# A change to a kernel

A Trainium2 kernel in raw Bass. Each change is traced through the code before it is run; then its result is given, and at the end why.

## The inputs

From the reference program:

~~~python
D_MODEL = 1024
BATCH = 1
SEQ = 512
DEPTH = 1
D_MIX = D_MODEL
D_HG = D_MIX // 2
HG_HEAD_DIM = 128
HG_HEADS = D_HG // HG_HEAD_DIM
D_RG = D_MIX - D_HG
RG_BLOCKS = 8
RG_BLOCK_DIM = D_RG // RG_BLOCKS
RG_CONV_W = 4
RG_CONV_LEFT = RG_CONV_W // 2
RG_C = 8.0
D_FF = 2816
CHUNK = 64
EPS = 1e-6
N_MOD = 9
IN_COLS = 5 * D_HG + 2 * D_RG
kernel_name = "hymba_hgrn2_rglru_macaron_adaln"
~~~

The reference program's inputs, by name, type and shape:

~~~text
x: float32 [1, 512, 1024]
c: float32 [1, 1024]
w_ada: float32 [1, 1024, 9216]
b_ada: float32 [1, 9216]
ffn1_norm: float32 [1, 1024]
ffn1_w1: float32 [1, 1024, 2816]
ffn1_w3: float32 [1, 1024, 2816]
ffn1_w2: float32 [1, 2816, 1024]
mix_norm: float32 [1, 1024]
w_in: float32 [1, 1024, 3584]
hg_lb_fwd: float32 [2, 512]
hg_lb_bwd: float32 [2, 512]
hg_out_norm: float32 [1, 128]
rg_conv_w: float32 [1, 4, 512]
rg_conv_b: float32 [1, 512]
rg_wa_fwd: float32 [1, 8, 64, 64]
rg_ba_fwd: float32 [1, 512]
rg_wx_fwd: float32 [1, 8, 64, 64]
rg_bx_fwd: float32 [1, 512]
rg_lam_fwd: float32 [1, 512]
rg_wa_bwd: float32 [1, 8, 64, 64]
rg_ba_bwd: float32 [1, 512]
rg_wx_bwd: float32 [1, 8, 64, 64]
rg_bx_bwd: float32 [1, 512]
rg_lam_bwd: float32 [1, 512]
w_out: float32 [1, 1024, 1024]
ffn2_norm: float32 [1, 1024]
ffn2_w1: float32 [1, 1024, 2816]
ffn2_w3: float32 [1, 1024, 2816]
ffn2_w2: float32 [1, 2816, 1024]
final_norm: float32 [1024]
~~~

## The kernel

This version passes the check below. Parts that the changes do not touch are left out, as marked.

~~~python
from contextlib import ExitStack
import numpy as np
import concourse.bass as bass
from concourse import mybir
F32 = mybir.dt.float32
F32R = mybir.dt.float32r
U8 = mybir.dt.uint8
ALU = mybir.AluOpType
ACT = mybir.ActivationFunctionType
P = 128
T = 512
D = 1024
FF = 2816
KD = D // P
KF = FF // P
TC = T // P
HEADS = 4
RT = 4
N_MOD = 9
EPS = 1e-6
UNIT = KD * P
# ... lines 22 to 29 left out
N_UNITS = U_FFN2 + 3 * KF
# ... lines 31 to 33 left out
           + [(w, 3) for w in "qfb"] + [("gate", 2), ("gate", 3)])
EVACS = [sum(w != "v" for w, _ in Z_UNITS[:m + 1]) for m in range(len(Z_UNITS))]
TANH_MIN = -1.0 + 2.0 ** -24
OUT_BLOCKS = ([(k, o) for k in range(6) for o in range(4)] + [(k, o) for k in range(5) for o in (4, 5)]
# ... lines 38 to 43 stand in the diff
_at = 0
for _name, _n in (("c", 8), ("b_ada", 72), ("norm0", 8), ("norm1", 8), ("norm2", 8), ("norm3", 8),
                  ("lb", 16), ("hg_norm", 1), ("conv_w", 16), ("conv_b", 4), ("ba", 8), ("bx", 8), ("lam", 8)):
    VEC[_name] = _at
    _at += _n
N_VEC = _at
def build(nc, xt, wu, wada, vecs_in, bd_in, consts_in, out):
    with ExitStack() as ctx:
        place = [nc.sbuf_base + (-nc.sbuf_base) % 64]
        def at(name, shape, dt, offset):
            n = int(np.prod(shape[1:])) * (1 if dt == U8 else 4)
            return nc.alloc_sbuf_tensor_at(name, shape, dt, offset=offset), offset + (n + 63) // 64 * 64
# ... lines 56 to 58 left out
        def sem(name):
            return ctx.enter_context(nc.semaphore(name))
        x = sb("x", [P, KD, T])
        h_at = place[0]
        hhi = sb("hhi", [P, KD, T], F32R)
        hlo = sb("hlo", [P, KD, T], F32R)
        raw = sb("raw", [P, 2, UNIT])
        whi = sb("whi", [P, 2, UNIT], F32R)
        wlo = sb("wlo", [P, 2, UNIT], F32R)
        vecs = sb("vecs", [P, N_VEC])
        ident = sb("ident", [P, P])
        ones = sb("ones", [P, P])
        epst = sb("epst", [P, 1])
        cs = sb("cs", [P, KD])
        mods = sb("mods", [P, N_MOD * KD])
        scale = sb("scale", [P, 3 * KD])
# ... lines 75 to 78 left out
        tmp = sb("tmp", [P, 2, T])
        small = sb("small", [P, 136])
        sp4, nsp4 = small[:, 0:8], small[:, 8:16]
        lbm, omh = small[:, 16:24], small[:, 24:32]
        nomh, omk = small[:, 120:128], small[:, 128:136]
# ... lines 84 to 94 stand in the diff
        outt, _ = at("outt", [P, KD, T], F32, arena)
        yhi, _ = at("yhi", [P, KD, T], F32R, h_at)
        ylo, _ = at("ylo", [P, KD, T], F32R, h_at + KD * T * 4)
        off = arena
        vn, off = at("vn", [P, TC, T], F32, off)
        pt, off = at("pt", [P, TC * TC, P], F32, off)
        w3, off = at("w3", [P, 2, 3, T], F32, off)
        cum, off = at("cum", [P, 2, 2, T], F32, off)
        dif, off = at("dif", [P, 2, 2, T], F32, off)
        dec, off = at("dec", [P, 2, 2, T], F32, off)
        qk, off = at("qk", [P, 2, 2, T], F32, off)
        lg, off = at("lg", [P, 2 * 517], F32, off)
        far, off = at("far", [P, 4, P], F32, off)
        tot, off = at("tot", [P, 2, TC], F32, off)
        etot, off = at("etot", [P, 2, 2, TC], F32, off)
        lgend, off = at("lgend", [P, TC], F32, off)
        masks, off = at("masks", [P, 7, P], U8, off)
        resets, off = at("resets", [P, T], F32, off)
        osb, osq = tmp[:, 0, :], tmp[:, 1, :]
        sg, off = at("sg", [P, HEADS, T], F32, off)
        xc, off = at("xc", [P, RT, T], F32, off)
        rxp, off = at("rxp", [P, RT, T + 4], F32, off)
        hr, _ = at("hr", [P, RT, T], F32, off - RT * (T + 4) * 4)
        gg, _ = at("gg", [P, RT, T], F32, off)
        ra, off = at("ra", [P, RT, T], F32, off)
        on, _ = at("on", [P, HEADS, T], F32, off)
        rt, off = at("rt", [P, RT, T], F32, off)
        ri, off = at("ri", [P, RT, T], F32, off)
        mask_f = dif[:].rearrange("p a l t -> p (a l t)")[:, 0:7 * P]
        a2 = tmp
        bd, off = at("bd", [P, 4, RT, P], F32, off)
# ... lines 126 to 137 stand in the diff
        ones_set, cs_done, small_done = sem("ones_set"), sem("cs_done"), sem("small_done")
        ada_added, mod_summed, mod_ready = sem("ada_added"), sem("mod_summed"), sem("mod_ready")
        cols_ready = sem("cols_ready")
        sq_done, sq_added, sq_used = sem("sq_done"), sem("sq_added"), sem("sq_used")
        rms_done, rinv_done = sem("rms_done"), sem("rinv_done")
        diag_done, rb_done, htmp_done = sem("diag_done"), sem("rb_done"), sem("htmp_done")
        hhi_done, hlo_done = sem("hhi_done"), sem("hlo_done")
        zq_done, gelu_done = sem("zq_done"), sem("gelu_done")
        silu_done, gate_prod, ghi_done, glo_done = sem("silu_done"), sem("gate_prod"), sem("ghi_done"), sem("glo_done")
        x_ready, out_ready, stored = sem("x_ready"), sem("out_ready"), sem("stored")
# ... lines 148 to 161 left out
        def vec(name, i=0, n=1):
            return vecs[:, VEC[name] + i:VEC[name] + i + n]
        def mod(name, i=0, n=1):
            m = MODS.index(name) * KD + i
            return mods[:, m:m + n]
        SHIFT = ("sh1", "sh2", "sh3")
        STEPS = 4 + len(LEVELS)
# ... lines 169 to 179 left out
            g = STEPS * h + s - n
            return (g // STEPS, g % STEPS) if g >= 0 else None
        block = ctx.enter_context(nc.Block())
        @block.sync
# ... lines 184 to 201 stand in the diff
                                  ).then_inc(raw_loaded[s], 16)
            for d in range(KD):
                sp_.wait_ge(out_ready, d + 1)
                sp_.dma_start(out[d * P:(d + 1) * P, :], outt[:, d, :]).then_inc(stored, 16)
            sp_.wait_ge(stored, 16 * KD)
        @block.gpsimd
        def _(pool):
            def add_squares(n, part):
                if part == 0:
                    pool.wait_ge(sq_done, KD * n + 4)
                    nc.gpsimd.tensor_tensor(sq[:, 0:2, :], sq[:, 0:2, :], sq[:, 2:4, :], ALU.add).then_inc(sq_added, 1)
                    pool.wait_ge(sq_added, 4 * n + 1)
                    nc.gpsimd.tensor_tensor(sq[:, 0, :], sq[:, 0, :], sq[:, 1, :], ALU.add).then_inc(sq_added, 1)
                else:
                    pool.wait_ge(sq_done, KD * n + 6)
                    nc.gpsimd.tensor_tensor(sq[:, 0, :], sq[:, 0, :], sq[:, 1, :], ALU.add).then_inc(sq_added, 1)
# ... lines 218 to 236 stand in the diff
            add_squares(1, 1)
            pool.wait_ge(unit_used, U_MIX)
            pool.wait_ge(sq_used, 3 * 2)
            pool.dma_start(bd[:], bd_in).then_inc(mix_loaded, 16)
            pool.dma_start(mask_f, consts_in[:, P + T:P + T + 7 * P]).then_inc(mix_loaded, 16)
            pool.dma_start(resets[:], consts_in[:, P:P + T]).then_inc(mix_loaded, 16)
# ... lines 243 to 251 left out
            for h in range(HEADS):
# ... lines 253 to 260 left out
                for i, hw in enumerate(LEVELS):
# ... lines 262 to 268 left out
                    nc.gpsimd.tensor_tensor(d5[:, :, :, 0, :], ref, c5[:, :, :, 0, :],
                                            ALU.subtract).then_inc(dif_done, 1)
# ... lines 271 to 274 left out
                    square_a(1, 3)
            for n in (2, 3):
                add_squares(n, 0)
                add_squares(n, 1)
# ... lines 279 to 285 stand in the diff
            def hi_u(u):
# ... lines 287 to 319 stand in the diff
            def ffn_up(n):
                for fp in range(2):
                    up_step(n, fp, fp, 0)
                nc.scalar.preload_act_table(ACT.Silu)
                with act.Fori(1, KF // 2) as i:
                    for fp in range(2):
                        up_step(n, 2 * i + fp, fp, i)
# ... lines 327 to 332 stand in the diff
                    hi_u(u + 2)
                    if half:
                        for d in range(4):
                            square(norm, d)
                    with act.Fori(0, (PAIR_UNITS if half else HALF_UNITS - 1) // 2) as i:
# ... lines 338 to 340 left out
                for d in range(4, KD):
                    if d < 7:
                        hi_u(u + PAIR_UNITS + d - 2)
                    square(norm, d)
                root(norm)
# ... lines 346 to 362 stand in the diff
            zi = {u: m for m, u in enumerate(Z_UNITS)}
            def z_bank(m):
                act.wait_ge(unit_used, U_MIX + m + 1)
                return bank[m % 2]
            def z_post(m):
                what, i = Z_UNITS[m]
                hi_u(U_MIX + m + 2)
                if what == "v":
                    if i == 3:
                        act.wait_ge(unit_used, U_MIX + m + 1)
# ... lines 373 to 556 left out
        def _(dve):
            def lo(j, slot):
                dve.wait_ge(hi_done, 2 * j + (slot + 1))
                nc.vector.tensor_tensor(wlo[:, slot, :], raw[:, slot, :], whi[:, slot, :],
                                        ALU.subtract).then_inc(lo_done, 1)
            def lo_u(u):
# ... lines 563 to 579 stand in the diff
                else:
# ... lines 581 to 589 stand in the diff
                dve.wait_ge(r_done, n + 1)
                nc.vector.tensor_tensor(diag[:], ident[:].unsqueeze(1).broadcast_to([P, TC, P]),
# ... lines 592 to 602 stand in the diff
                        nc.vector.scalar_tensor_tensor(tmp[:, d % 2, :], x[:, d, :], scale[:, KD * n + d:KD * n + d + 1],
                                                       rb(n), ALU.mult, ALU.mult).then_inc(htmp_done, 1)
                    if d:
                        dve.wait_ge(hhi_done, KD * n + d)
                        nc.vector.scalar_tensor_tensor(hlo[:, d - 1, :], tmp[:, (d - 1) % 2, :], mod(SHIFT[n], d - 1),
                                                       hhi[:, d - 1, :], ALU.add, ALU.subtract).then_inc(hlo_done, 1)
# ... lines 609 to 615 stand in the diff
                dve.wait_ge(silu_done, f + (KF * n + 1))
# ... lines 617 to 623 stand in the diff
                                        ALU.subtract).then_inc(glo_done, 1)
                for k in ks[2:4]:
                    ada_add(mod_j, k)
            def update(n, d, src):
                if n == 1:
                    dve.wait_ge(unit_used, U_OUT + max(OUT_BLOCKS.index((KD - 1, d)) // 8 + 1, 5 + (d > 1)))
                else:
                    dve.wait_ge(unit_used, (U_FFN1, U_FFN2)[n // 2] + 2 * KF + HALF_UNITS
                                + (0 if d < 4 else PAIR_UNITS + d - 3))
                nc.vector.scalar_tensor_tensor(x[:, d, :], src, gates[:, KD * n + d:KD * n + d + 1], x[:, d, :],
# ... lines 634 to 640 stand in the diff
                    nc.vector.scalar_tensor_tensor(scale[:, KD * (n + 1):KD * (n + 2)], mod(sc, 0, KD), 1.0,
                                                   vec(f"norm{n + 1}", 0, KD), ALU.add, ALU.mult).then_inc(cols_ready, 1)
# ... lines 643 to 649 stand in the diff
                    if n == 0 and half == 0:
                        small_values()
                    if half:
                        for d in range(4):
# ... lines 654 to 680 left out
            def small_values():
# ... lines 682 to 699 left out
                step(nc.vector.tensor_tensor(lb_e[:, 8:16], lb_e[:, 8:16], t8, ALU.mult))
                step(nc.vector.tensor_tensor(t9, lb_e[:, 0:8], lb_e[:, 8:16], ALU.add))
                step(nc.vector.tensor_tensor(t9, t9, lb_e[:, 0:8], ALU.subtract))
                step(nc.vector.tensor_scalar(omh, t9, -0.5, 0.5, ALU.mult, ALU.add))
# ... lines 704 to 732 stand in the diff
            h_split(1)
            zi = {u: m for m, u in enumerate(Z_UNITS)}
            nc.vector.memset(rxp[:, :, 0:2], 0.0).then_inc(rxp_zero, 1)
            nc.vector.memset(rxp[:, :, 2 + T:4 + T], 0.0).then_inc(rxp_zero, 1)
            conv = [0]
            def convolve(ct):
                dve.wait_ge(z_evac, ct + 1)
                dve.wait_ge(rxp_zero, 2)
                for j in range(4):
                    tap = vec("conv_w", 4 * j + ct)
                    src = rxp[:, ct, j:j + T]
                    if j == 0:
                        ins = nc.vector.tensor_scalar(xc[:, ct, :], src, tap, vec("conv_b", ct), ALU.mult, ALU.add)
                    else:
                        ins = nc.vector.scalar_tensor_tensor(xc[:, ct, :], src, tap, xc[:, ct, :], ALU.mult, ALU.add)
# ... lines 748 to 930 left out
            y_lower(6)
            rms_inverse(3, orms_done, orinv_done, odiag_done)
            o_norm(3)
# ... lines 934 to 940 stand in the diff
                update(1, d, bank[d])
            rms_inverse(2, rms_done, rinv_done, diag_done)
            lo_u(U_OUT + 9)
            h_split(2)
# ... lines 945 to 950 left out
            dve.wait_ge(rb_done, 4)
            for d in range(KD):
                nc.vector.scalar_tensor_tensor(outt[:, d, :], x[:, d, :], vec("norm3", d), rb(3), ALU.mult,
# ... lines 954 to 961 stand in the diff
            def up_step(n, f, fp, i):
                j = (U_FFN1, U_FFN2)[n] // 2 + 2 * i + fp
                if isinstance(f, int) and f == 0:
                    for t in range(KD + 2):
                        for s, k in ((0, t), (1, t - 2)):
                            if not 0 <= k < KD:
                                continue
                            if k == 0:
                                pe.wait_ge(lo_done, 2 * j + 1 + s)
                            if s == 0:
                                pe.wait_ge(hlo_done, KD * (0, 2)[n] + k + 1)
                            ins = three(bank[2 * s], s, k * P, hhi[:, k, :], hlo[:, k, :], k == 0, k == KD - 1)
                            if k == KD - 1:
                                ins.then_inc(unit_used, 1)
                    return
                for s in range(2):
                    pe.wait_ge(lo_done, 2 * j + (s + 1))
                    if not (isinstance(f, int) and f < 2) or n:
                        pe.wait_ge((silu_done, gate_prod)[s], f + (KF * n - 1))
                    for k in range(KD):
# ... lines 982 to 990 stand in the diff
                ins.then_inc(mod_summed, 1)
            def down_unit(half, slot, rhs, first, last, wait_for):
                wait_for()
                for t in range(2):
                    rhi, rlo = rhs(t)
                    for d in range(4):
                        ins = three(bank[(4, 0)[half] + d], slot, (4 * t + d) * P, rhi, rlo, first and t == 0,
                                    last and t == 1)
                ins.then_inc(unit_used, 1)
            def rhs_of(k):
                return lambda t: tuple(g[:, bass.ds(k + t, 1), :].rearrange("p a t -> p (a t)") for g in (ghi, glo))
            def ffn_down(n):
                u0 = (U_FFN1, U_FFN2)[n] + 2 * KF
                for half in range(2):
                    u = u0 + HALF_UNITS * half
                    def wait_for(u=u, half=half):
# ... lines 1007 to 1013 stand in the diff
                    with pe.Fori(0, (PAIR_UNITS - 1 if half else HALF_UNITS - 3) // 2) as i:
                        for s in range(2):
                            v = u + 1 + s
                            def wait_in(v=v, s=s, half=half):
                                pe.wait_ge(lo_done, 2 * i + (v + 1))
                                if half == 0:
                                    pe.wait_ge(glo_done, 4 * i + (KF * n + 4 + 2 * s))
                            down_unit(half, v % 2, rhs_of(4 * i + (2 + 2 * s)), False, False, wait_in)
# ... lines 1022 to 1036 left out
            def norm_sums(n, part):
                if part == 0 and n:
                    pe.wait_ge(x_ready, KD * (n - 1) + 4)
                if part < 2:
                    pe.wait_ge(sq_added, 4 * n + 2 + 2 * part)
                else:
                    pe.wait_ge(sq_done, KD * n + 8)
                slot = (0, 0, 3)[part]
                for c in range(TC):
                    ins = nc.tensor.matmul(sums(n)[:, c:c + 1], sq[:, slot, c * P:(c + 1) * P], ones[:, 0:1],
                                           start=(part == 0 and c == 0), stop=(part == 2), skip_group_check=True)
                ins.then_inc(sq_used, 1)
            def keep_busy(b, n):
                for _ in range(n):
                    nc.tensor.matmul(bank[b][:, 0:P], ident[:], ones[:], start=True, stop=True)
# ... lines 1052 to 1059 left out
            def norm_rb(n):
                pe.wait_ge(diag_done, n + 1)
                nc.tensor.matmul(rb(n), ones[:], diag[:].rearrange("p c t -> p (c t)"), start=True,
                                 stop=True).then_inc(rb_done, 1)
# ... lines 1064 to 1087 stand in the diff
            norm_turn(1, 5)
            zi = {u: m for m, u in enumerate(Z_UNITS)}
            def z_half(m, part):
                u = U_MIX + m
                what, i = Z_UNITS[m]
                if part == 0:
                    pe.wait_ge(lo_done, u + 1)
                if what == "v":
# ... lines 1096 to 1101 left out
                    for c in range(TC):
                        dst, cc = bank[2 + c], slice(c * P, (c + 1) * P)
# ... lines 1104 to 1248 left out
def layout(inputs):
# ... lines 1250 to 1254 left out
        units.append(np.stack([_col_units(w1), _col_units(w3)], axis=1).reshape(2 * KF, P, UNIT))
# ... lines 1256 to 1259 left out
    z = _col_units(w_in)
    units.append(np.stack([v[t] if what == "v" else z[Z_COLUMN[what] // P + t] for what, t in Z_UNITS]))
    w_out = i["w_out"][0]
    units.append(_block_units(np.concatenate([w_out[T:], w_out[:T]]), OUT_BLOCKS))
# ... lines 1264 to 1269 stand in the diff
            _cols(i["hg_out_norm"][0]), _cols(i["rg_conv_w"][0].reshape(-1)), _cols(i["rg_conv_b"][0])]
    for a, b in (("rg_ba_fwd", "rg_ba_bwd"), ("rg_bx_fwd", "rg_bx_bwd"), ("rg_lam_fwd", "rg_lam_bwd")):
        vecs += [_cols(i[a][0]), _cols(i[b][0])]
    bd = np.zeros((P, 4, RT, P), np.float32)
# ... lines 1274 to 1296 left out
~~~

## The check

Each version is built for the chip and then run in the instruction-level simulator with its race detector on. The run must end, and the outputs must be finite and agree with the reference within bounds. A version can fail by a data race, a semaphore race, a deadlock, NaN or inf, wrong values, a read of memory that it has not written, or a refusal by the build. The simulator fills memory that was never written with NaN and refuses most reads of bytes that still belong to an earlier tile. The race detector takes semaphore waits and drains, with what follows from them, as order. Queue order serves between TensorE's matmuls and transposes, except in the row-tile case below; on another engine it does not order a compute instruction's write after an earlier compute instruction's read, whatever the distance. It also counts as data races, when nothing orders them, two engines on one PSUM bank and 32-partition quadrant, reads included; two matmuls from different row tiles of one tiling mode into one bank and quadrant; and two Pool instructions in which different Q7 cores both read or both write the same 16 partitions, the cores being counted from each operand's start partition. A wait on an engine's compute instruction covers its earlier compute instructions. Most reads of SBUF or PSUM bytes last written under another tensor's name are refused, padding included.

## Change 1, to the kernel above

~~~diff
--- before.py
+++ after.py
@@ -38,6 +38,8 @@
               + [(k, o) for k in (6, 7) for o in range(4)] + [(k, o) for k in (5, 6, 7) for o in (4, 5)]
               + [(k, o) for o in (6, 7) for k in range(KD)])
 Z_COLUMN = {"q": 0, "f": 512, "b": 1024, "v": 1536, "g": 2048, "rx": 2560, "gate": 3072}
+BLOCKS = 4
+ON_PE = (4, 2, 2, 0)
 MODS = ("sc1", "sh1", "g1", "sh2", "sc2", "g2", "sh3", "sc3", "g3")
 MOD_AT = {"sh1": 0, "sc1": 1, "g1": 2, "sh2": 3, "sc2": 4, "g2": 5, "sh3": 6, "sc3": 7, "g3": 8}
 VEC = {}
@@ -84,11 +86,17 @@
         half_b, half_gain = small[:, 56:72], small[:, 72:73]
         arena = place[0]
         off = arena
+        early, off = at("early", [P, BLOCKS, KD, T], F32, off)
+        raw2, off = at("raw2", [P, 2, UNIT], F32, off)
+        whi2, off = at("whi2", [P, 2, UNIT], F32R, off)
+        wlo2, off = at("wlo2", [P, 2, UNIT], F32R, off)
+        off = arena
         ghi, off = at("ghi", [P, KF, T], F32R, off)
         glo, off = at("glo", [P, KF, T], F32R, off)
         sq, off = at("sq", [P, 4, T], F32, off)
         silu_sb, off = at("silu_sb", [P, T], F32, off)
         g32, off = at("g32", [P, T], F32, off)
+        sq0, _ = at("sq0", [P, KD, T], F32, off)
         ada, off = at("ada", [P, 4, D], F32, off)
         acc, off = at("acc", [P, D], F32, off)
         fin, off = at("fin", [P, D], F32, off)
@@ -126,12 +134,22 @@
         psum = ctx.enter_context(nc.psum_tensor("psum", [P, 8, T], F32))
         bank = [psum[:, b, :] for b in range(8)]
         modp = psum[:, 5, 0:8]
+        xr, rbs = sq, g32
+        def modq(q):
+            return bank[(5, 4)[q % 2]][:, 0:4]
+        def of_block(t, q):
+            return t[:, 0:2 * KD].rearrange("p (m d) -> p m d", m=2)[:, :, 2 * q:2 * q + 2]
         def sums(n):
             return bank[(6, 6, 0, 6, 7)[n]][:, 0:TC]
         def rb(n):
             return bank[(7, 7, 1, 7, 7)[n]]
-        vecs_loaded, x_loaded, mix_loaded = sem("vecs_loaded"), sem("x_loaded"), sem("mix_loaded")
-        ada_first = [sem(f"ada_first{i}") for i in range(4)]
+        vecs_loaded, mix_loaded = sem("vecs_loaded"), sem("mix_loaded")
+        x_loaded = [sem(f"x_loaded{i}") for i in range(4)]
+        first_loaded = [sem(f"first_loaded{i}") for i in range(4 * BLOCKS)]
+        first_added, block_summed, block_ready, xr_done = (sem("first_added"), sem("block_summed"), sem("block_ready"),
+                                                           sem("xr_done"))
+        rb_copied = sem("rb_copied")
+        extra_loaded = [sem(f"extra_loaded{i}") for i in range(2)]
         ada_loaded = [sem(f"ada_loaded{i}") for i in range(4)]
         raw_loaded = [sem(f"raw_loaded{i}") for i in range(2)]
         hi_done, lo_done, unit_used = sem("hi_done"), sem("lo_done"), sem("unit_used")
@@ -184,18 +202,20 @@
         def _(sp_):
             sp_.dma_start(vecs[:], vecs_in).then_inc(vecs_loaded, 16)
             sp_.dma_start(ident[:], consts_in[:, 0:P]).then_inc(vecs_loaded, 16)
-            for k in range(4):
-                sp_.dma_start(ada[:, k, :], wada[k]).then_inc(ada_first[k], 16)
-            for i in range(2):
-                n = KD // 2
-                sp_.dma_start(x[:, n * i:n * i + n, :], xt[T * i:T * i + T].rearrange("(d p) t -> p d t", p=P)
-                              ).then_inc(x_loaded, 16)
-            for k in range(4, 16):
-                sp_.wait_ge(ada_added, k - 3)
-                sp_.dma_start(ada[:, k % 4, :], wada[k]).then_inc(ada_first[k % 4], 16)
-            for u in range(2):
-                sp_.dma_start(raw[:, u, :], wu[u]).then_inc(raw_loaded[u], 16)
-            with sp_.Fori(1, N_UNITS // 2) as j:
+            for i in range(4):
+                n = KD // 4
+                sp_.dma_start(x[:, n * i:n * i + n, :], xt[n * P * i:n * P * i + n * P].rearrange("(d p) t -> p d t", p=P)
+                              ).then_inc(x_loaded[i], 16)
+            for q in range(BLOCKS):
+                for i in range(4):
+                    n = 4 * q + i
+                    sp_.dma_start(early[:, q, 2 * i:2 * i + 2, :].rearrange("p k c -> p (k c)"), wada[n]
+                                  ).then_inc(first_loaded[n], 16)
+                if q < 2:
+                    for u in range(2):
+                        sp_.dma_start((raw, raw2)[q][:, u, :], wu[2 * q + u]
+                                      ).then_inc((raw_loaded, extra_loaded)[q][u], 16)
+            with sp_.Fori(2, N_UNITS // 2) as j:
                 for s in range(2):
                     sp_.wait_ge(lo_done, 2 * j + (s - 1))
                     sp_.dma_start(raw[:, s, :], wu[bass.ds(2 * j + s, 1)].rearrange("a p n -> p (a n)")
@@ -218,19 +238,30 @@
                     pool.wait_ge(sq_done, KD * n + 7)
                     pool.wait_ge(sq_added, 4 * n + 3)
                     nc.gpsimd.tensor_tensor(sq[:, 0, :], sq[:, 0, :], sq[:, 2, :], ALU.add).then_inc(sq_added, 1)
-            add_squares(0, 0)
-            add_squares(0, 1)
+            def lower(u, raw, up, low):
+                pool.wait_ge(hi_done, u + 1)
+                nc.gpsimd.tensor_tensor(low[:, u % 2, :], raw[:, u % 2, :], up[:, u % 2, :], ALU.subtract
+                                        ).then_inc(lo_done, 1)
+            def x_rooted(d):
+                nc.gpsimd.tensor_tensor(xr[:, d - 4, :], x[:, d, :], rbs[:], ALU.mult).then_inc(xr_done, 1)
+            for u in range(2):
+                lower(u, raw, whi, wlo)
+            pool.wait_ge(rb_copied, 1)
+            x_rooted(4)
+            x_rooted(5)
+            for u in range(2, 4):
+                lower(u, raw2, whi2, wlo2)
+            x_rooted(6)
+            x_rooted(7)
+            pool.wait_ge(sq_added, 4)
+            pool.wait_ge(first_loaded[-1], 16)
             for k in range(8):
-                pool.wait_ge(ada_added, 13 + k)
+                if k >= 4:
+                    pool.wait_ge(ada_added, k - 3)
                 pool.dma_start(ada[:, k % 4, :], wada[16 + k]).then_inc(ada_loaded[k % 4], 16)
-                if k == 3:
-                    for u in range(2):
-                        pool.wait_ge(hi_done, u + 1)
-                        nc.gpsimd.tensor_tensor(wlo[:, u, :], raw[:, u, :], whi[:, u, :], ALU.subtract
-                                                ).then_inc(lo_done, 1)
             with pool.Fori(3, N_MOD) as j:
                 for k in range(8):
-                    pool.wait_ge(ada_added, 8 * j + (k - 3))
+                    pool.wait_ge(ada_added, 8 * j + (k - 19))
                     pool.dma_start(ada[:, k % 4, :], wada[bass.ds(8 * j + k, 1)].rearrange("a p n -> p (a n)")
                                    ).then_inc(ada_loaded[k % 4], 16)
             add_squares(1, 0)
@@ -279,7 +310,7 @@
         @block.scalar
         def _(act):
             def hi(j, slot):
-                act.wait_ge(raw_loaded[slot], 16 * (j + 1))
+                act.wait_ge(raw_loaded[slot], 16 if isinstance(j, int) and j == 0 else 16 * j)
                 if not (isinstance(j, int) and j == 0):
                     act.wait_ge(unit_used, 2 * j + (slot - 1))
                 nc.scalar.activation(whi[:, slot, :], raw[:, slot, :], ACT.Copy).then_inc(hi_done, 1)
@@ -287,33 +318,57 @@
                 if u < N_UNITS:
                     hi(u // 2, u % 2)
             def square(n, d):
-                if n == 0:
-                    act.wait_ge(x_loaded, 16 * 2)
-                else:
-                    act.wait_ge(x_ready, KD * (n - 1) + d + 1)
-                if d >= 4:
-                    act.wait_ge(sq_used, 3 * n + 1)
-                elif n:
-                    act.wait_ge(sq_used, 3 * n)
+                act.wait_ge(x_ready, KD * (n - 1) + d + 1)
+                act.wait_ge(sq_used, 3 * n + (d >= 4))
                 nc.scalar.activation(sq[:, d % 4, :], x[:, d, :], ACT.Square).then_inc(sq_done, 1)
             def root(n):
                 act.wait_ge(sq_used, 3 * (n + 1))
                 nc.scalar.activation(rms[:], sums(n), ACT.Sqrt, bias=epst[:], scale=1.0 / D).then_inc(rms_done, 1)
+            def first_square(d):
+                act.wait_ge(x_loaded[d // 2], 16)
+                nc.scalar.activation(sq0[:, d, :], x[:, d, :], ACT.Square).then_inc(sq_done, 1)
+            def hi_extra(slot):
+                act.wait_ge(extra_loaded[slot], 16)
+                nc.scalar.activation(whi2[:, slot, :], raw2[:, slot, :], ACT.Copy).then_inc(hi_done, 1)
+            def first_h(d):
+                q = d // 2
+                if d < 4:
+                    act.wait_ge(block_ready, 2 * q + 1)
+                    act.wait_ge(htmp_done, d + 1)
+                    nc.scalar.activation(hhi[:, d, :], tmp[:, d % 2, :], ACT.Identity, bias=mod("sh1", d)
+                                         ).then_inc(hhi_done, 1)
+                else:
+                    act.wait_ge(block_ready, 2 * q + 2)
+                    act.wait_ge(xr_done, d - 3)
+                    nc.scalar.activation(hhi[:, d, :], xr[:, d - 4, :], ACT.Identity, bias=mod("sh1", d),
+                                         scale=scale[:, d:d + 1]).then_inc(hhi_done, 1)
+                    act.wait_ge(hlo_done, d - 1)
+                    nc.scalar.activation(tmp[:, d % 2, :], xr[:, d - 4, :], ACT.Identity, bias=mod("sh1", d),
+                                         scale=scale[:, d:d + 1]).then_inc(htmp_done, 1)
             def h_upper(n):
-                if n == 0:
-                    act.wait_ge(mod_ready, 2)
                 for d in range(KD):
                     act.wait_ge(htmp_done, KD * n + d + 1)
                     nc.scalar.activation(hhi[:, d, :], tmp[:, d % 2, :], ACT.Identity,
                                          bias=mod(SHIFT[n], d)).then_inc(hhi_done, 1)
+            def hi_second(slot):
+                act.wait_ge(raw_loaded[slot], 32)
+                act.wait_ge(unit_used, slot + 1)
+                nc.scalar.activation(whi[:, slot, :], raw[:, slot, :], ACT.Copy).then_inc(hi_done, 1)
             def up_step(n, f, fp, i):
                 j = (U_FFN1, U_FFN2)[n] // 2 + 2 * i + fp
-                hi(j + 1, 0)
+                is_early = isinstance(f, int) and KF * n + f < 2
+                if not is_early:
+                    hi(j + 1, 0)
+                elif f:
+                    hi_second(0)
                 act.wait_ge(unit_used, 2 * j + 1)
                 if not (isinstance(f, int) and KF * n + f == 0):
                     act.wait_ge(gate_prod, f + KF * n)
                 nc.scalar.activation(silu_sb[:], bank[fp], ACT.Silu).then_inc(silu_done, 1)
-                hi(j + 1, 1)
+                if not is_early:
+                    hi(j + 1, 1)
+                elif f:
+                    hi_second(1)
                 act.wait_ge(gate_prod, f + (KF * n + 1))
                 nc.scalar.activation(ghi[:, bass.ds(f, 1), :].rearrange("p a t -> p (a t)"), g32[:],
                                      ACT.Copy).then_inc(ghi_done, 1)
@@ -327,6 +382,10 @@
             def ffn_down(n):
                 norm = (1, 3)[n]
                 u0 = (U_FFN1, U_FFN2)[n] + 2 * KF
+                if n == 0:
+                    act.wait_ge(small_done, 1)
+                    nc.scalar.activation(small[:, 32:40], small[:, 32:40], ACT.Exp).then_inc(cs_done, 1)
+                    nc.scalar.activation(small[:, 40:56], small[:, 40:56], ACT.Exp).then_inc(cs_done, 1)
                 nc.scalar.preload_act_table(ACT.Sqrt)
                 for half in range(2):
                     u = u0 + HALF_UNITS * half
@@ -346,17 +405,21 @@
                 hi_u(u + HALF_UNITS + 1)
             act.wait_ge(vecs_loaded, 32)
             nc.scalar.activation(cs[:], vec("c", 0, 8), ACT.Silu).then_inc(cs_done, 1)
-            act.wait_ge(small_done, 1)
-            nc.scalar.activation(small[:, 32:40], small[:, 32:40], ACT.Exp).then_inc(cs_done, 1)
-            nc.scalar.activation(small[:, 40:56], small[:, 40:56], ACT.Exp).then_inc(cs_done, 1)
             nc.scalar.preload_act_table(ACT.Sqrt)
             for d in range(KD):
-                square(0, d)
+                first_square(d)
             act.wait_ge(ones_set, 2)
             root(0)
             hi(0, 0)
+            first_h(0)
+            act.wait_ge(rb_done, 1)
+            nc.scalar.activation(rbs[:], rb(0), ACT.Copy).then_inc(rb_copied, 1)
             hi(0, 1)
-            h_upper(0)
+            first_h(1)
+            hi_extra(0)
+            hi_extra(1)
+            for d in range(2, KD):
+                first_h(d)
             ffn_up(0)
             ffn_down(0)
             h_upper(1)
@@ -563,17 +626,14 @@
                 if u < N_UNITS:
                     lo(u // 2, u % 2)
             def ada_add(j, k):
-                if isinstance(j, int) and j < 2:
-                    dve.wait_ge(ada_first[k % 4], 32 * j + 16 * (k // 4 + 1))
-                else:
-                    dve.wait_ge(ada_loaded[k % 4], 32 * j + (16 * (k // 4 + 1) - 64))
-                if not (isinstance(j, int) and j == 0 and k == 0):
-                    dve.wait_ge(ada_added, 8 * j + k)
+                dve.wait_ge(ada_loaded[k % 4], 32 * j + (16 * (k // 4 + 1) - 64))
+                if not (isinstance(j, int) and j == 2 and k == 0):
+                    dve.wait_ge(ada_added, 8 * j + (k - 16))
                 dst = acc
                 if k == 7:
                     dst = fin
-                    if not (isinstance(j, int) and j == 0):
-                        dve.wait_ge(mod_summed, 1 * j)
+                    if not (isinstance(j, int) and j == 2):
+                        dve.wait_ge(mod_summed, j - 2)
                 if k == 0:
                     nc.vector.tensor_scalar(dst[:], ada[:, k % 4, :], cs[:, k:k + 1], None,
                                             ALU.mult).then_inc(ada_added, 1)
@@ -581,9 +641,57 @@
                     nc.vector.scalar_tensor_tensor(dst[:], ada[:, k % 4, :], cs[:, k:k + 1], acc[:], ALU.mult,
                                                    ALU.add).then_inc(ada_added, 1)
             def mod_bias(j):
-                dve.wait_ge(mod_summed, j + 1)
+                dve.wait_ge(mod_summed, j - 1)
                 nc.vector.tensor_tensor(mods[:, bass.ds(8 * j, 8)], modp, vecs[:, bass.ds(8 * j + VEC["b_ada"], 8)],
                                         ALU.add).then_inc(mod_ready, 1)
+            def add_first_squares(i):
+                dve.wait_ge(sq_done, 4 * i + 4)
+                a = 4 * i
+                nc.vector.tensor_tensor(sq0[:, a:a + 2, :], sq0[:, a:a + 2, :], sq0[:, a + 2:a + 4, :], ALU.add
+                                        ).then_inc(sq_added, 1)
+                dve.wait_ge(sq_added, 2 * i + 1)
+                nc.vector.tensor_tensor(sq0[:, a, :], sq0[:, a, :], sq0[:, a + 1, :], ALU.add).then_inc(sq_added, 1)
+            def block_add(q, k):
+                n = sum(KD - ON_PE[i] for i in range(q)) + k - ON_PE[q]
+                half = slice(T * (q % 2), T * (q % 2) + T)
+                dve.wait_ge(first_loaded[4 * q + k // 2], 16)
+                dst = acc[:, half]
+                if k == KD - 1:
+                    dst = fin[:, half]
+                    if q >= 2:
+                        dve.wait_ge(block_summed, q - 1)
+                if k == ON_PE[q]:
+                    if q >= 2:
+                        dve.wait_ge(first_added, n)
+                    nc.vector.tensor_scalar(dst, early[:, q, k, :], cs[:, k:k + 1], None, ALU.mult).then_inc(first_added, 1)
+                else:
+                    dve.wait_ge(first_added, n)
+                    nc.vector.scalar_tensor_tensor(dst, early[:, q, k, :], cs[:, k:k + 1], acc[:, half], ALU.mult,
+                                                   ALU.add).then_inc(first_added, 1)
+            def block_columns(q):
+                dve.wait_ge(block_summed, q + 1)
+                nc.vector.tensor_tensor(of_block(mods, q), modq(q).rearrange("p (m d) -> p m d", m=2),
+                                        of_block(vecs[:, VEC["b_ada"]:VEC["b_ada"] + 2 * KD], q), ALU.add
+                                        ).then_inc(block_ready, 1)
+                dve.wait_ge(block_ready, 2 * q + 1)
+                d = 2 * q
+                nc.vector.scalar_tensor_tensor(scale[:, d:d + 2], mod("sc1", d, 2), 1.0, vec("norm0", d, 2), ALU.add,
+                                               ALU.mult).then_inc(block_ready, 1)
+            def first_tmp(d):
+                dve.wait_ge(block_ready, 2 * (d // 2) + 2)
+                if d >= 2:
+                    dve.wait_ge(hlo_done, d - 1)
+                nc.vector.scalar_tensor_tensor(tmp[:, d % 2, :], x[:, d, :], scale[:, d:d + 1], rb(0), ALU.mult,
+                                               ALU.mult).then_inc(htmp_done, 1)
+            def first_lower(d):
+                dve.wait_ge(hhi_done, d + 1)
+                if d < 4:
+                    nc.vector.scalar_tensor_tensor(hlo[:, d, :], tmp[:, d % 2, :], mod("sh1", d), hhi[:, d, :], ALU.add,
+                                                   ALU.subtract).then_inc(hlo_done, 1)
+                else:
+                    dve.wait_ge(htmp_done, d + 1)
+                    nc.vector.tensor_tensor(hlo[:, d, :], tmp[:, d % 2, :], hhi[:, d, :], ALU.subtract
+                                            ).then_inc(hlo_done, 1)
             def rms_inverse(n, done, r_done, d_done):
                 dve.wait_ge(done, n + 1)
                 nc.vector.reciprocal(rinv[:], rms[:]).then_inc(r_done, 1)
@@ -592,11 +700,8 @@
                                         rinv[:].unsqueeze(2).broadcast_to([P, TC, P]), ALU.mult).then_inc(d_done, 1)
             def h_split(n):
                 dve.wait_ge(rb_done, n + 1)
-                dve.wait_ge(cols_ready, 2 * n + 1)
+                dve.wait_ge(cols_ready, 2 * n)
                 for d in range(KD + 1):
-                    if n == 0 and d == 1:
-                        mod_bias(1)
-                        dve.wait_ge(mod_ready, 2)
                     if d < KD:
                         if d >= 2:
                             dve.wait_ge(hlo_done, KD * n + d - 1)
@@ -609,7 +714,9 @@
             def up_step(n, f, fp, i, mod_j=None):
                 j = (U_FFN1, U_FFN2)[n] // 2 + 2 * i + fp
                 ks = range(4 * fp, 4 * fp + 4) if mod_j is not None else ()
-                lo(j + 1, 0)
+                after_first = not (isinstance(f, int) and KF * n + f == 0)
+                if after_first:
+                    lo(j + 1, 0)
                 for k in ks[0:2]:
                     ada_add(mod_j, k)
                 dve.wait_ge(unit_used, 2 * j + 2)
@@ -617,7 +724,8 @@
                 if not (isinstance(f, int) and KF * n + f == 0):
                     dve.wait_ge(glo_done, f + KF * n)
                 nc.vector.tensor_tensor(g32[:], silu_sb[:], bank[2 + fp], ALU.mult).then_inc(gate_prod, 1)
-                lo(j + 1, 1)
+                if after_first:
+                    lo(j + 1, 1)
                 dve.wait_ge(ghi_done, f + (KF * n + 1))
                 nc.vector.tensor_tensor(glo[:, bass.ds(f, 1), :].rearrange("p a t -> p (a t)"), g32[:],
                                         ghi[:, bass.ds(f, 1), :].rearrange("p a t -> p (a t)"),
@@ -634,7 +742,7 @@
                                                ALU.mult, ALU.add).then_inc(x_ready, 1)
             def columns(n):
                 g, sc = ("g1", "g2", "g3")[n], ("sc2", "sc3")[n] if n < 2 else None
-                dve.wait_ge(mod_ready, N_MOD)
+                dve.wait_ge(mod_ready, N_MOD - 2)
                 nc.vector.tensor_scalar(gates[:, KD * n:KD * n + KD], mod(g, 0, KD), (0.5, 1.0, 0.5)[n], None,
                                         ALU.mult).then_inc(cols_ready, 1)
                 if sc:
@@ -643,7 +751,7 @@
             def ffn_down(n):
                 branch, u0 = (0, 2)[n], (U_FFN1, U_FFN2)[n] + 2 * KF
                 columns(branch)
-                dve.wait_ge(cols_ready, (3, 6)[n])
+                dve.wait_ge(cols_ready, (2, 5)[n])
                 for half in range(2):
                     u = u0 + HALF_UNITS * half
                     lo_u(u + 2)
@@ -704,29 +812,37 @@
                 step(nc.vector.tensor_tensor(lbm, t9, omh, ALU.add))
                 nc.vector.tensor_scalar(nomh, omh, -1.0, None, ALU.mult)
                 nc.vector.tensor_scalar(omk, lbm, -1.0, 1.0, ALU.mult, ALU.add).then_inc(small_done, 1)
+            add_first_squares(0)
             dve.wait_ge(cs_done, 1)
-            for k in range(8):
-                ada_add(0, k)
-            for k in range(8):
-                ada_add(1, k)
-                if k == 3:
-                    mod_bias(0)
-                if k == 4:
-                    rms_inverse(0, rms_done, rinv_done, diag_done)
-            dve.wait_ge(mod_ready, 1)
-            nc.vector.scalar_tensor_tensor(scale[:, 0:KD], mod("sc1", 0, KD), 1.0, vec("norm0", 0, KD), ALU.add,
-                                           ALU.mult).then_inc(cols_ready, 1)
-            h_split(0)
+            block_add(0, 4)
+            add_first_squares(1)
+            for k in range(5, KD):
+                block_add(0, k)
+            rms_inverse(0, rms_done, rinv_done, diag_done)
+            block_columns(0)
+            dve.wait_ge(rb_done, 1)
+            for q in range(BLOCKS):
+                if q:
+                    for k in range(ON_PE[q], KD):
+                        block_add(q, k)
+                    block_columns(q)
+                if q < 2:
+                    first_tmp(2 * q)
+                    first_tmp(2 * q + 1)
+                first_lower(2 * q)
+                first_lower(2 * q + 1)
             for fp in range(2):
-                up_step(0, fp, fp, 0, 2)
-            with dve.Fori(1, 7) as i:
+                up_step(0, fp, fp, 0)
+            for fp in range(2):
+                up_step(0, 2 + fp, fp, 1, 2)
+            with dve.Fori(2, 8) as i:
                 for fp in range(2):
-                    up_step(0, 2 * i + fp, fp, i, i + 2)
-                mod_bias(i + 1)
+                    up_step(0, 2 * i + fp, fp, i, i + 1)
+                mod_bias(i)
             for fp in range(2):
-                up_step(0, 14 + fp, fp, 7)
+                up_step(0, 16 + fp, fp, 8)
             mod_bias(8)
-            with dve.Fori(8, KF // 2) as i:
+            with dve.Fori(9, KF // 2) as i:
                 for fp in range(2):
                     up_step(0, 2 * i + fp, fp, i)
             ffn_down(0)
@@ -934,7 +1050,7 @@
             lo_u(U_OUT + 5)
             y_lower(7)
             columns(1)
-            dve.wait_ge(cols_ready, 5)
+            dve.wait_ge(cols_ready, 4)
             for d in range(KD):
                 if d in (0, 4, 7):
                     lo_u(U_OUT + (6 if d == 0 else 7 if d == 4 else 8))
@@ -954,8 +1070,8 @@
                                                ALU.mult).then_inc(out_ready, 1)
         @block.tensor
         def _(pe):
-            def three(dst, slot, col, rhi, rlo, start, stop):
-                a, b = whi[:, slot, col:col + P], wlo[:, slot, col:col + P]
+            def three(dst, slot, col, rhi, rlo, start, stop, up=whi, low=wlo):
+                a, b = up[:, slot, col:col + P], low[:, slot, col:col + P]
                 nc.tensor.matmul(dst, a, rhi, start=start, stop=False)
                 nc.tensor.matmul(dst, a, rlo, start=False, stop=False)
                 return nc.tensor.matmul(dst, b, rhi, start=False, stop=stop)
@@ -982,9 +1098,9 @@
                         ins = three(bank[2 * s + fp], s, k * P, hhi[:, k, :], hlo[:, k, :], k == 0, k == KD - 1)
                     ins.then_inc(unit_used, 1)
             def mod_sum(j):
-                pe.wait_ge(ada_added, 8 * j + 8)
-                if not (isinstance(j, int) and j == 0):
-                    pe.wait_ge(mod_ready, 1 * j)
+                pe.wait_ge(ada_added, 8 * j - 8)
+                if not (isinstance(j, int) and j == 2):
+                    pe.wait_ge(mod_ready, j - 2)
                 for t in range(KD):
                     ins = nc.tensor.matmul(modp[:, t:t + 1], fin[:, t * P:(t + 1) * P], ones[:, 0:1], start=True,
                                            stop=True)
@@ -1007,7 +1123,7 @@
                         pe.wait_ge(lo_done, u + 1)
                         if half == 0:
                             pe.wait_ge(glo_done, KF * n + 2)
-                            pe.wait_ge(mod_ready, N_MOD)
+                            pe.wait_ge(mod_ready, N_MOD - 2)
                         else:
                             pe.wait_ge(glo_done, KF * n + KF)
                     down_unit(half, u % 2, rhs_of(0), True, False, wait_for)
@@ -1064,24 +1180,80 @@
             pe.wait_ge(vecs_loaded, 32)
             pe.wait_ge(ones_set, 2)
             pe.wait_ge(sq_done, 1)
-            keep_busy(4, 11)
-            norm_sums(0, 0)
-            mod_sum(0)
-            keep_busy(4, 7)
-            norm_sums(0, 1)
-            norm_sums(0, 2)
-            keep_busy(4, 3)
+            def block_direct(q, k):
+                pe.wait_ge(cs_done, 1)
+                pe.wait_ge(first_loaded[4 * q + k // 2], 16)
+                if q >= 2 and k == 0:
+                    pe.wait_ge(block_ready, 2 * q - 3)
+                for c in range(4):
+                    nc.tensor.matmul(modq(q)[:, c:c + 1], early[:, q, k, c * P:(c + 1) * P], cs[:, k:k + 1],
+                                     start=(k == 0 and c == 0), stop=False, skip_group_check=True)
+            def block_sums(q):
+                pe.wait_ge(first_added, sum(KD - n for n in ON_PE[:q + 1]))
+                if q >= 2:
+                    pe.wait_ge(block_ready, 2 * q - 3)
+                for c in range(4):
+                    ins = nc.tensor.matmul(modq(q)[:, c:c + 1], fin[:, T * (q % 2) + c * P:T * (q % 2) + (c + 1) * P],
+                                           ones[:, 0:1], start=(ON_PE[q] == 0 and c == 0), stop=(c == 3),
+                                           skip_group_check=True)
+                ins.then_inc(block_summed, 1)
+            def first_norm_sums(i):
+                pe.wait_ge(sq_added, 2 * i + 2)
+                for c in range(TC):
+                    ins = nc.tensor.matmul(sums(0)[:, c:c + 1], sq0[:, 4 * i, c * P:(c + 1) * P], ones[:, 0:1],
+                                           start=(i == 0 and c == 0), stop=(i == 1), skip_group_check=True)
+                ins.then_inc(sq_used, 1 + i)
+            def first_unit(u, ks):
+                pe.wait_ge(lo_done, u + 1)
+                up, low = ((whi, wlo), (whi2, wlo2))[u // 2]
+                for k in ks:
+                    pe.wait_ge(hlo_done, k + 1)
+                    ins = three(bank[2 * (u % 2) + u // 2], u % 2, k * P, hhi[:, k, :], hlo[:, k, :], k == 0, k == KD - 1,
+                                up, low)
+                if KD - 1 in ks:
+                    ins.then_inc(unit_used, 1)
+            keep_busy(7, 16)
+            block_direct(0, 0)
+            block_direct(0, 1)
+            first_norm_sums(0)
+            block_direct(0, 2)
+            block_direct(0, 3)
+            first_norm_sums(1)
+            keep_busy(7, 4)
+            block_sums(0)
             norm_rb(0)
-            keep_busy(4, 8)
-            mod_sum(1)
-            keep_busy(4, 8)
+            keep_busy(4, 10)
+            first_unit(0, range(0, 2))
+            block_direct(1, 0)
+            block_direct(1, 1)
+            first_unit(1, range(0, 2))
+            block_sums(1)
+            block_direct(2, 0)
+            block_direct(2, 1)
+            for k in range(2, 4):
+                for u in range(2):
+                    first_unit(u, range(k, k + 1))
+            first_unit(2, range(0, 4))
+            block_sums(2)
+            first_unit(3, range(0, 4))
+            for k in range(4, 6):
+                for u in range(2):
+                    first_unit(u, range(k, k + 1))
+            block_sums(3)
+            for u in range(2, 4):
+                first_unit(u, range(4, 6))
+            for u in range(4):
+                first_unit(u, range(6, 8))
             for fp in range(2):
-                up_step(0, fp, fp, 0)
-            with pe.Fori(1, 8) as i:
+                up_step(0, 2 + fp, fp, 1)
+            up_step(0, 4, 0, 2)
+            mod_sum(2)
+            up_step(0, 5, 1, 2)
+            with pe.Fori(3, 9) as i:
                 up_step(0, 2 * i, 0, i)
-                mod_sum(i + 1)
+                mod_sum(i)
                 up_step(0, 2 * i + 1, 1, i)
-            with pe.Fori(8, KF // 2) as i:
+            with pe.Fori(9, KF // 2) as i:
                 for fp in range(2):
                     up_step(0, 2 * i + fp, fp, i)
             ffn_down(0)
@@ -1264,6 +1436,8 @@
     ffn(i["ffn2_w1"][0], i["ffn2_w3"][0], i["ffn2_w2"][0])
     order = [MOD_AT[m] for m in MODS]
     wada = i["w_ada"][0].reshape(KD, P, N_MOD, D).transpose(2, 0, 1, 3)[order].reshape(N_MOD * KD, P, D)
+    head = wada[:2 * KD].reshape(2, 4, 2, P, BLOCKS, 2 * P).transpose(4, 1, 3, 2, 0, 5).reshape(4 * BLOCKS, P, D)
+    wada = np.concatenate([head, wada[2 * KD:]])
     vecs = [_cols(i["c"][0]), _cols(i["b_ada"][0].reshape(N_MOD, D)[order].reshape(-1)),
             _cols(i["ffn1_norm"][0]), _cols(i["mix_norm"][0]), _cols(i["ffn2_norm"][0]), _cols(i["final_norm"]),
             _cols(i["hg_lb_fwd"][0]), _cols(i["hg_lb_bwd"][0]), _cols(i["hg_lb_fwd"][1]), _cols(i["hg_lb_bwd"][1]),
~~~

### Trace

1. Hunks in order.
- Constants `BLOCKS = 4`, `ON_PE = (4, 2, 2, 0)`.
- Arena: new `early`, `raw2`, `whi2`, `wlo2` over `ghi`/`glo`; `sq0` over `ada`.
- Aliases `xr = sq`, `rbs = g32`; `modq` in banks 5 and 4; new semaphores.
- Sync: `x` in four DMAs, `early` in 16, `raw`/`raw2` units 0 to 3, loop from j=2.
- Pool: `lower`, `x_rooted`, `ada` loads with `ada_added` counts lowered by 16.
- ACT: `hi` wait, `first_square`, `hi_extra`, `first_h`, `hi_second`, Exp pair moved, new prologue.
- DVE: `ada_add`/`mod_bias` counts, `block_add`, `block_columns`, `first_tmp`, `first_lower`, `cols_ready` counts lowered by 1, modulation sums one trip later.
- PE: `three` takes weights, `block_direct`, `block_sums`, `first_unit`, new prologue.
- Host: `head` relayout of `wada[:16]`.

2. Bytes from `arena`. `early` is 4·8·512·4 = 65536: block q at 16384·q. `raw2` 65536–73728, `whi2` to 81920, `wlo2` to 90112. `ghi` is 22·2048 = 45056 and `glo` runs 45056–90112, so `sq` starts clear at 90112. `sq0` (16384) equals `ada`. No growth.

3. Do the first `ghi`/`glo` writes overtake `early` readers? `ghi[:, 0]` (bytes 0–2048, block 0) follows `gate_prod` 1, which follows `dve.wait_ge(unit_used, 2 * j + 2)`; that increment comes from `first_unit(1, range(6, 8))`, after every `block_direct`, and `gate_prod` is a DVE instruction later than all `block_add`. `glo[:, 0]` starts at 45056, inside block 2, read by DVE `block_add(2, 6..7)`; PE waited `first_added` 16 in `block_sums(2)` before `unit_used` 2. `raw2` onward is `glo` f≥10, long after `unit_used` 4. Ordered.

4. `ada` over `sq0`. Pool waits `sq_added` 4 before the DMA. That covers ACT's writes and DVE's adds. PE also reads `sq0[:, 0]` and `sq0[:, 4]` in `first_norm_sums`. Pool earlier ran `pool.wait_ge(rb_copied, 1)`: `rb_copied` ← `rb_done` 1 ← `norm_rb(0)`, a PE instruction later than both sums. Closed through that chain.

5. `xr` and `rbs`. ACT reads bank 7 for `rbs` after `rb_done` 1. Pool writes `xr[:, 0..3]`, `xr_done` 1..4; `first_h(d)` waits `d - 3`. DVE's first write of `g32` follows `unit_used` 2 ← `hlo_done` 8 ← `htmp_done` 8 ← ACT's wait on `xr_done` 4. Pool's reads are finished by then.

6. Bank 7, `rb(0)`. Two engines now read it. ACT's order is `hi(0, 0)`, `first_h(0)`, the `rbs` copy, `hi(0, 1)`, `first_h(1)`. DVE's order for q=0 is `first_tmp(0)`, `first_tmp(1)`, `first_lower(0)`, `first_lower(1)`. Both `first_tmp` read `rb(0)` on all 128 partitions.
- `first_tmp(0)` against the copy: `first_h(0)` waits `htmp_done` 1, so ACT's copy follows it.
- `first_tmp(1)` against the copy: its only wait is `dve.wait_ge(block_ready, 2 * (d // 2) + 2)`, which is 2, and `d >= 2` is false. Before the copy ACT has waited `block_ready` 1, `htmp_done` 1 and `rb_done` 1. `htmp_done` 2 is waited only in `first_h(1)`, after the copy. DVE waits nothing from ACT between `rms_done` and `first_lower(0)`, and `rb_copied` is waited only by Pool.

So does anything order the ACT read of bank 7 and the DVE read in `first_tmp(1)`? Neither direction has a wait: `hi(0, 0)` waits `raw_loaded`, and `first_h(0)`'s activation has no tie to `first_tmp(1)`. The Trainium skill, page "PSUM — Partial Sum Buffer", states that a ScalarE read and a VectorE read of one bank and quadrant at once raise the collision error, and the check counts two engines on one bank with reads included. This pair is unordered on every schedule: a data race.
- `first_tmp(2)` waits `hlo_done` 1 ← `hhi_done` 1, before the copy, but DVE has passed `first_lower(1)`'s `hhi_done` 2, which is after the copy. Only d=1 is exposed.

7. Banks 5 and 4. `block_direct(0, 0)` starts bank 5 once at `k == 0 and c == 0`; columns 1–3 overwrite on cleared bits, then accumulate. `block_columns(0)` reads after `block_summed` 1. `block_direct(2, 0)` waits `block_ready` 2·2−3 = 1, the read of `modq(0)`. `keep_busy(4, 10)` precedes `block_direct(1, 0)` on PE. `block_sums(3)` waits `block_ready` 3, the read of `modq(1)`, and starts the group since `ON_PE[3] == 0`. `mod_sum(2)` writes bank 5 after `lo_done` increments from DVE that are later than `block_columns(2)`. No conflict here.

8. `first_added`. Counts per block 4, 6, 6, 8, sums 4, 10, 16, 24, which `block_sums` waits. `block_add(1, 3)`: n = 4+1 = 5, the write of k=2. `block_add(2, 2)` waits 10 before rewriting `acc[:, 0:512]`. `fin` halves at q≥2 wait `block_summed` q−1. Consistent.

9. `lo_done` and `hi_done`. ACT increments `hi_done` 1, 2, then `hi_extra` 3, 4; Pool gives `lo_done` 1..4. Sync j=2 waits `lo_done` 3 and 4 before reloading `raw`, whose Pool readers were 1 and 2. `raw_loaded` reaches 32 for unit 4, matching `hi_second`; `hi(3, slot)` waits 48 = 16·3. DVE `lo(2, 0)` waits `hi_done` 5 ← `unit_used` 1 ← `lo_done` 4 (`first_unit(3, ...)`), so Pool's and DVE's increments cannot swap. `lo(2, 1)` follows `unit_used` 2 through `hi_second(1)`.

10. Deadlock in the prologue? PE `first_unit(2, range(0, 4))` needs `lo_done` 3 ← `hi_extra(0)`, after `first_h(1)`; no wait on later PE work. `first_h(4)` needs `block_ready` 6 ← `block_sums(2)` ← `hlo_done` 4, available. `first_h(6)` needs `block_sums(3)`, after `hlo_done` 6. `first_h(4)` rewrites `tmp[:, 0]` after `hlo_done` 3, the read by `first_lower(2)`. `htmp_done` 5 from ACT follows DVE's 4 via `first_h(3)`. No cycle.

11. Modulation loop. `ada_add(2, k)` now sits in f=2,3; `mod_sum(2)` waits 8·2−8 = 8. DVE i=2 adds j=3, whose k=7 waits `mod_summed` 1, then `mod_bias(2)` waits 1. PE i=3 `mod_sum(3)` waits 16 and `mod_ready` 1. Last: j=8 at i=7, `mod_sum(8)` waits 56, `mod_ready` ends at 7 = `N_MOD - 2`. Pool j=3, k=0 waits 5, the read of slot 0 at k=4. `sq_used` after norm 0 is 1+2 = 3 as before. `cols_ready`: 2 after `columns(0)`, 4, 5, matching.

12. The moved Exp pair waits `small_done` 1 inside ACT's `ffn_down(0)`, while DVE calls `small_values()` in its own; the body and the origin of count 1 are left out.

13. Weighing. The counts close, and no space or operand fault shows in the printed lines. The unordered pair in step 6, ACT's `rbs` copy and DVE's `first_tmp(1)` on bank 7, lacks order on every schedule and comes in the prologue, ahead of anything in step 12. The forecast is a data race as a PSUM bank conflict.

Verdict before the run: it fails with a data race (chance of passing: 4 in 100).

### Result

The version failed with a data race.

~~~text
PsumBankConflict: PSUM bank conflict (core 0): Activation READ(psum) and the earlier DVE READ(psum) both use PSUM bank 7, partitions 0-31, and nothing orders them: the earlier instruction is DVE instruction #21 and engine Activation is only synchronized with DVE instructions through #20.
Prior Instruction I-1466 : DVE TensorScalarPtr wait:S[block_ready]>=2 out=[dt.float32@tmp_66_set+512:[[1024, 128], [1, 512]]] in=[dt.float32@x_49_set+512:[[4096, 128], [1, 512]], dt.float32@scale_61_set+1:[[24, 128], [1, 1]], dt.float32@psum_set+3584:[[4096, 128], [1, 512]]] op0=AluOpType.mult reverse0=False op1=AluOpType.mult reverse1=False apply_transpose=False is_tensor_scalar_addr=False is_scalar_tensor_tensor=True is_tensor_tensor_scan=False negate_second_output=False  update:S[htmp_done]++1
Current Instruction I-471 : ACT Activation wait:S[rb_done]>=1 out=[dt.float32@g32_76_set:[[512, 128], [1, 512]]] in=[dt.float32@psum_set+3584:[[4096, 128], [1, 512]], 0, 1, 0] func=ActivationFunctionType.Copy  update:S[rb_copied]++1
~~~

## Trying a fix

Step 6 found this: the Activation READ waiting `S[rb_done]>=1` is the `rbs` copy, and DVE I-1466, writing `tmp_66_set+512` after `block_ready` 2, is `first_tmp(1)`, both on bank 7. The copy must wait for that read, whose `htmp_done` increment is the second.

~~~diff
--- before.py
+++ after.py
@@ -414,4 +414,5 @@
             first_h(0)
             act.wait_ge(rb_done, 1)
+            act.wait_ge(htmp_done, 2)
             nc.scalar.activation(rbs[:], rb(0), ACT.Copy).then_inc(rb_copied, 1)
             hi(0, 1)
~~~

`htmp_done` 2 puts the copy behind both early reads of bank 7. `first_tmp(1)` needs only `block_ready` 2, so no cycle forms, and `first_tmp(2)` follows `hhi_done` 2, which comes after the copy. The third increment of `htmp_done` is therefore ordered after the new wait. No count or space changes. The remaining risk is a later fault the first one hid, most likely around the moved Exp pair, whose `small_done` origin is not printed. Chance of passing: 83 in 100.

The patched version passed the check.

The run confirms that the wait on `htmp_done` 2 cures the fault for the check; the patched version was not run on a chip. "The copy must wait for that read" is too strong: `first_tmp(1)` waiting `rb_copied` 1 would also order the pair (not run). Given up is the overlap of `first_tmp(1)` with the copy and the ACT work behind it.

## Why change 1 failed

The rule comes from the check and the message, and the page "PSUM — Partial Sum Buffer" of the Trainium skill agrees: two engines on one bank and quadrant collide, reads included. Before the change DVE alone read `rb(0)`. On a chip an overlap raises the collision error and readers mostly get wrong data, so the harm is real (not run).

The trace in hindsight. The forecast of the trace was right, and step 6 decided it. Step 12 left the Exp pair open on left-out lines. The patched version keeps that pair unchanged, as it keeps the accesses of steps 4, 7, 8, 9 and 11, so the check accepts them there. The trace named no second fault, and the run showed none.

To carry over. When a change adds an access of a PSUM bank by one engine, list every access that the other engines make to that bank in the same 32-partition quadrants, reads included, and find an order in one direction for each, by a wait or a chain of waits; a wait on the first of two such accesses does not cover the second.
